# A change to a kernel

A Trainium2 kernel in Tile for eight cores. Each change is traced through the code before it is run; then its result is given, and at the end why.

## The inputs

From the reference program:

~~~python
D_MODEL = 1024
BATCH = 1
SEQ = 128
DEPTH = 2
DEC_BATCH = 1
DEC_SEQ = 1024
PAST_LEN = 256
GRID_W = 64
N_MIXERS = 2
N_GLA_LAYERS = (DEPTH + N_MIXERS - 1) // N_MIXERS
N_FNET_LAYERS = DEPTH // N_MIXERS
GLA_HEADS = 4
GLA_QK = D_MODEL // 2
GLA_V = D_MODEL
GLA_DK = GLA_QK // GLA_HEADS
GLA_DV = GLA_V // GLA_HEADS
GATE_RANK = 16
GATE_TAU = 16.0
CHUNK = 64
GLA_IN = 2 * GLA_QK + 2 * GLA_V + 2 * GATE_RANK
FNET_GROUPS = 4
FNET_GW = D_MODEL // FNET_GROUPS
FFN_DIM = 2816
CONV_W = 3
EPS = 1e-6
kernel_name = "hybrid_gla_fnet_diffusion_step"
_drawn_inputs = setup_float32
def setup_float32(seed: int = 0) -> dict:
    key = jax.random.key(0)
    ks = jax.random.split(key, 24)
    f32 = jnp.float32
    nrm = lambda k, shape, s: jax.random.normal(k, shape, f32) * s
    D = D_MODEL
    return {
        'x_prompt': nrm(ks[0], (BATCH, SEQ, D), 1.0),
        'x_sample': nrm(ks[1], (DEC_BATCH, DEC_SEQ, D), 1.0),
        'state_gla': nrm(ks[2], (DEC_BATCH, N_GLA_LAYERS, 2, GLA_HEADS, GLA_DK, GLA_DV), 0.5),
        'c': nrm(ks[3], (DEC_BATCH, D), 1.0),
        'c_ctx': nrm(ks[4], (D,), 1.0),
        'norm_mix_g': 1.0 + nrm(ks[5], (DEPTH, D), 0.02),
        'norm_ffn_g': 1.0 + nrm(ks[6], (DEPTH, D), 0.02),
        'w_mod': nrm(ks[7], (DEPTH, D, 6 * D), 0.5 * D ** -0.5),
        'b_mod': nrm(ks[8], (DEPTH, 6 * D), 0.02),
        'gla_w_in': nrm(ks[9], (N_GLA_LAYERS, D, GLA_IN), D ** -0.5),
        'gla_w_g2': nrm(ks[10], (N_GLA_LAYERS, 2, GATE_RANK, GLA_QK), GATE_RANK ** -0.5),
        'gla_b_g': nrm(ks[11], (N_GLA_LAYERS, 2, GLA_QK), 0.1),
        'gla_norm_g': 1.0 + nrm(ks[12], (N_GLA_LAYERS, GLA_DV), 0.02),
        'gla_w_o': nrm(ks[13], (N_GLA_LAYERS, GLA_V, D), GLA_V ** -0.5),
        'fnet_w_in': nrm(ks[14], (N_FNET_LAYERS, D, D), D ** -0.5),
        'fnet_w_o': nrm(ks[15], (N_FNET_LAYERS, D, D), D ** -0.5),
        'ffn_w_up': nrm(ks[16], (DEPTH, D, 2 * FFN_DIM), D ** -0.5),
        'ffn_conv_w': nrm(ks[17], (DEPTH, CONV_W, FFN_DIM), CONV_W ** -0.5),
        'ffn_conv_b': nrm(ks[18], (DEPTH, FFN_DIM), 0.02),
        'ffn_w_down': nrm(ks[19], (DEPTH, FFN_DIM, D), FFN_DIM ** -0.5),
        'final_norm_g': 1.0 + nrm(ks[20], (D,), 0.02),
    }
def setup_float32(seed=0):
    import zlib
    import numpy as np
    out = dict(_drawn_inputs(seed))
    spreads = {}
    factors = {'state_gla': 8.0,
     'norm_ffn_g': 7.225,
     'gla_norm_g': 8.0,
     'ffn_conv_b': 8.0,
     'final_norm_g': 2.946}
    for name, (base, spread) in spreads.items():
        noise = np.random.default_rng([zlib.crc32(name.encode()), seed]).standard_normal(out[name].shape)
        drawn = base * np.exp(spread * noise) if base else spread * noise
        out[name] = __import__('jax').numpy.asarray(drawn.astype(out[name].dtype))
    for name, factor in factors.items():
        out[name] = (out[name] * factor).astype(out[name].dtype)
    return out
def setup_inputs():
    return {k: jnp.asarray(v).astype(jnp.bfloat16) for k, v in setup_float32(0).items()}
~~~

## The kernel

This version passes the check below. Parts that the changes do not touch are left out, as marked.

~~~python
import numpy as np
import ml_dtypes
from concourse import bass, mybir
BF = mybir.dt.bfloat16
F32 = mybir.dt.float32
OP = mybir.AluOpType
AF = mybir.ActivationFunctionType
AX = mybir.AxisListType
ALL = [list(range(8))]
C8 = ("core_a", "core_b", "hbm")
T = 144
FB = [(0, 128), (128, 128), (256, 96)]
def input_shard_spec():
    return {
        "x_prompt": (None, C8, None),
        "x_sample": (None, C8, None),
        "state_gla": (None, None, None, ("core_a", "core_b"), None, "hbm"),
        "c": (None, C8),
        "c_ctx": (C8,),
        "w_mod": (None, C8, None),
        "ffn_conv_w": (None, None, C8),
        "ffn_conv_b": (None, C8),
        "ffn_w_down": (None, C8, None),
    }
# ... lines 25 to 31 left out
    sb = ((p[:, None] >= np.arange(16)[None, :]) & (p[:, None] < 16)).astype(np.float64)
# ... lines 33 to 50 left out
def kernel(tc, ins, outs):
    nc = tc.nc
    V, S, P, G = nc.vector, nc.scalar, nc.tensor, nc.gpsimd
    ET = mybir.EngineType
# ... lines 55 to 58 left out
    SYNC = mybir.DependencyInfo(mybir.DependencyClass.Sync, mybir.DependencyReason.DATA)
    with tc.sbuf_pool(name="sb", bufs=1) as sp, tc.psum_pool(name="ps", bufs=8) as pp, \
            tc.manual_schedule(engines={ET.PE, ET.Activation, ET.DVE, ET.SP}):
        def sb(shape, dt=BF, name=None, tag=None, bufs=1):
            return sp.tile(shape, dt, name=name, tag=tag or name, bufs=bufs)
        def ps(dt=F32):
            return pp.tile([128, 512 if dt == F32 else 1024], dt, name="ps", tag="ps")
        def ld(out, in_, eng=None, after=None):
            i = (eng or nc.sync).dma_start(out=out, in_=in_)
            if after is not None:
                tc.add_manual_dep(i.ins, after.ins.name, SYNC)
            return i
        chain = []
        st = {}
        def ldc(out, in_, n=3):
            i = ld(out, in_, after=chain[-n] if len(chain) >= n else None)
            chain.append(i)
            return i
        def coll(dst, src, pat, kind):
            with tc.collective(replica_groups=ALL, shared_outs=[dst], sems=1) as cc:
                (recv,) = cc.sems
                inc = cc.remote_dma_broadcast_einops(dst, src, remote_sem=recv, **{kind: pat})
                cc.wait_inc(recv, inc, acquire=[dst])
        def a2a(dst, src):
            coll(dst, src, "R p S f -> S p R f", "rearrange")
        def ag(dst, src):
            coll(dst, src, "R p f -> S p R f", "repeat")
        def TT(o, a, b, op):
            return V.tensor_tensor(o, a, b, op)
        NLE = "natural_log_exp_and_others"
        SIL = "silu_and_others"
# ... lines 90 to 96 left out
        wm0 = sb([128, 6144], BF, "wm0")
        wqk = sb([128, 8, 1056], BF, "wqk")
# ... lines 99 to 140 left out
        MOD = sb([128, 96, 2], F32, "MOD")
        BM = sb([128, 128], F32, "BM")
        BM2 = sb([128, 64], F32, "BM2")
        mp = sb([128, 96, 2], F32, "mp")
        mall = sb([128, 8, 112], F32, "mall")
        def mods_part(b0, b1, w, cs):
            p = ps()
            for b in range(b0, b1):
                P.matmul(p[:, (b - b0) * 2:(b - b0) * 2 + 2], w[:, (b % 48) * 128 - cs:(b % 48) * 128 + 128 - cs], sc[:], start=True, stop=True)
            return V.tensor_copy(mp[:, b0:b1, :].rearrange("p a b -> p (a b)"), p[:, 0:(b1 - b0) * 2])
        def mods_ag(b0, b1):
            n = (b1 - b0) * 2
            ag(mall[:, :, 0:n], mp[:, b0:b1, :].rearrange("p a b -> p (a b)"))
        def mods_sum(b0, b1):
            n = (b1 - b0) * 2
            mv = MOD[:, b0:b1, :].rearrange("p a b -> p (a b)")
            V.tensor_reduce(mv, mall[:, :, 0:n].rearrange("p r f -> p f r"), AX.X, OP.add)
            TT(MOD[:, b0:b1, :], MOD[:, b0:b1, :], BM[:, b0:b1].unsqueeze(2).to_broadcast([128, b1 - b0, 2]), OP.add)
# ... lines 159 to 183 left out
        S.activation(sqf[:, 0:1024], xl[:], AF.Square, accum_out=ssq[:, 0:1])
        V.scalar_tensor_tensor(xg0[:], xc[:], 1.0, xc[:], OP.mult, OP.mult, accum_out=ssq[0:16, 1:2])
        S.activation(rs0[:], ssq[:], AF.Ln, bias=epst[:], scale=1.0 / 1024)
        S.activation(rs0[:], rs0[:], AF.Exp, scale=-0.5)
        xnl = sb([128, 1024], BF, "xnl", tag="act", bufs=3)
        xnc = sb([16, 1024], BF, "xnc", tag="RS")
        V.tensor_scalar(xnl[:], xl[:], rs0[:, 0:1], None, OP.mult)
        V.tensor_scalar(xnc[:], xc[:], rs0[0:16, 1:2], None, OP.mult)
        pn0, pn1, pnc = ps(BF), ps(BF), ps(BF)
        for k in range(8):
# ... lines 194 to 201 left out
        def rstd_of(sqv, w, out, n=1024.0):
            p = ps()
            for k in range(8):
                P.matmul(p[:, 0:w], ones, sqv[:, k, :], start=(k == 0), stop=(k == 7))
            S.activation(out, p[:, 0:w], AF.Ln, bias=epst[:], scale=1.0 / n)
            S.activation(out, out, AF.Exp, scale=-0.5)
        def gain(l, j, goff):
            g = sb([128, 8, 2], F32, f"G{l}{j}")
            b0 = l * 48 + (j + 1) * 8
            V.scalar_tensor_tensor(g[:], MOD[:, b0:b0 + 8, :], 1.0, BM[:, goff:goff + 8].unsqueeze(2).to_broadcast([128, 8, 2]), OP.add, OP.mult)
            b1 = l * 48 + j * 8
            return g, MOD[:, b1:b1 + 8, :]
        mods_sum(0, 16)
        g, bb = gain(0, 0, 96)
        hT = sb([128, 8, T], BF, "h")
        for k in range(4):
            V.tensor_scalar(hT[:, k, 0:128], pn0[:, k * 128:(k + 1) * 128], g[:, k, 0:1], bb[:, k, 0:1], OP.mult, OP.add)
            S.activation(hT[:, 4 + k, 0:128], pn1[:, k * 128:(k + 1) * 128], AF.Identity, bias=bb[:, 4 + k, 0:1], scale=g[:, 4 + k, 0:1])
        hct = sb([128, 8, 16], F32, "hct", tag="Dc1")
        TT(hct[:], pnc[:, 0:128].rearrange("p (k t) -> p k t", k=8), g[:, :, 1:2].to_broadcast([128, 8, 16]), OP.mult)
        TT(hT[:, :, 128:144], hct[:], bb[:, :, 1:2].to_broadcast([128, 8, 16]), OP.add)
        def proj(w, c0, rhs, nb, evict, group=2, wd=T):
            for b in range(0, nb, group):
                p = ps()
                for i in range(group):
                    for k in range(8):
                        P.matmul(p[:, i * wd:(i + 1) * wd], w[:, k, c0 + (b + i) * 128:c0 + (b + i + 1) * 128], rhs(k), start=(k == 0), stop=(k == 7))
                evict(b, p)
        p = ps()
        for k in range(8):
            P.matmul(p[0:32, 0:T], wqk[:, k, 1024:1056], hT[:, k, :], start=(k == 0), stop=(k == 7))
        glr = sb([33, T], BF, "glr", tag="vrows")
        V.memset(glr[32:33, :], 1.0)
# ... lines 235 to 237 left out
        PP = sb([128, 2, 4 * T + 1], F32, "PP", tag="u")
        V.memset(PP[:, 0, 0:1], 0.0)
        V.memset(PP[:, 1, 0:1], 0.0)
        for z in range(2):
            for i0 in (0, 2):
                p = ps()
                for i in range(2):
                    s = z * 4 + i0 + i
                    P.matmul(p[:, i * T:(i + 1) * T], w2[:, s * 128:(s + 1) * 128], glr[:], start=True, stop=True)
                c0, c1 = (z * 4 + i0) * T, (z * 4 + i0 + 2) * T
                S.activation(gl_[:, c0:c1], p[:, 0:2 * T], AF.Abs)
                V.tensor_scalar(gm[:, c0:c1], p[:, 0:2 * T], 0.0, None, OP.min)
            zc = slice(z * 4 * T, (z + 1) * 4 * T)
            S.activation(gl_[:, zc], gl_[:, zc], AF.Exp, scale=-1.0)
            S.activation(gl_[:, zc], gl_[:, zc], AF.Ln, bias=1.0)
        qk = sb([128, 8, T], BF, "qk", tag="act", bufs=3)
        vT = G1[:, 0:1152].rearrange("p (a t) -> p a t", a=8)
        KS = G1[:, 1152:2176].rearrange("p (a t) -> p a t", a=8)
        kst = G1[:, 2176:3200].rearrange("p (a t) -> p a t", a=8)
        El = G1[:, 4224:5248].rearrange("p (a t) -> p a t", a=8)
        KSC = G1[:, 5248:5376].rearrange("p (a t) -> p a t", a=8)
        hk = lambda k: hT[:, k, :]
        f2 = lambda ap: ap.rearrange("p a t -> p (a t)")
        proj(wqk, 512, hk, 4, lambda b, p: S.copy(f2(qk[:, 4 + b:6 + b, :]), p[:, 0:2 * T]))
        DD1 = sb([128, 2, 8, 128], F32, "DD1", tag="HA")
        DD2 = sb([128, 2, 8, 128], F32, "DD2", tag="HB")
        D1, D2, Dd, Dl = DD1[:, 0], DD1[:, 1], DD2[:, 0], DD2[:, 1]
        Dc1 = sb([128, 8, 16], F32, "Dc1")
        Dc2 = sb([128, 8, 16], F32, "Dc2")
        dec = sb([128, 8, 2], F32, "dec")
        EAB = sb([128, 4, 8, 128], BF, "EAB", tag="yrB")
        E1, E2, Ep, Em = EAB[:, 0], EAB[:, 1], EAB[:, 2], EAB[:, 3]
        Ec1 = sb([128, 8, 16], BF, "Ec1")
        Ec2 = sb([128, 8, 16], BF, "Ec2")
        Ecd = sb([128, 8, 16], BF, "Ecd")
        QS = sb([128, 8, 128], BF, "QS", tag="act", bufs=3)
        W3 = sb([128, 3072], BF, "W3", tag="wd")
        QD, KD, XL = (W3[:, i * 1024:(i + 1) * 1024].rearrange("p (a t) -> p a t", a=8) for i in range(3))
        QC = sb([128, 8, 16], BF, "QC")
        KDC = sb([128, 8, 16], BF, "KDC")
        r16 = 1.0 / 16
        PSz = [PP[:, z, 0:576].rearrange("p (s t) -> p s t", t=T) for z in range(2)]
        PIz = [PP[:, z, 1:577].rearrange("p (s t) -> p s t", t=T) for z in range(2)]
        bc = lambda ap, n: ap.to_broadcast([128, 4, n])
        zsl = [slice(0, 4), slice(4, 8)]
        ql, kl = qk[:, 0:4, 0:128], qk[:, 4:8, 0:128]
        qc, kc = qk[:, 0:4, 128:144], qk[:, 4:8, 128:144]
        M_ = lambda o, a, b: TT(o, a, b, OP.mult)
        vt = sb([128, 1024], BF, "vt", tag="act", bufs=3)
        def vproj(b):
            p = ps()
            for i in range(2):
                for k in range(8):
                    P.matmul(p[:, i * T:(i + 1) * T], wv[:, k, (b + i) * 128:(b + i + 1) * 128], hT[:, k, :], start=(k == 0), stop=(k == 7))
            S.copy(f2(vT[:, b:2 + b, :]), p[:, 0:2 * T])
        def GD(z):
            zs, X, PS_, PI_ = zsl[z], (PIz if z == 0 else PSz)[z], PSz[z], PIz[z]
            GT = lambda o, a, b: G.tensor_tensor(o, a, b, OP.subtract)
            for i in range(2):
                GT(Dd[:, zs, 64 * i:64 * i + 64], X[:, :, 64 * i:64 * i + 64], bc(PI_[:, :, 64 * i + 31:64 * i + 32], 64))
            GT(Dl[:, zs, :], X[:, :, 0:128], bc(PI_[:, :, 63:64], 128))
            if z == 1:
                GT(D2[:, zs, :], X[:, :, 0:128], bc(PI_[:, :, 127:128], 128))
                GT(Dc2[:, zs, :], X[:, :, 128:144], bc(PI_[:, :, 143:144], 16))
            else:
                GT(D1[:, zs, :], X[:, :, 0:128], bc(PS_[:, :, 0:1], 128))
                GT(Dc1[:, zs, :], X[:, :, 128:144], bc(PS_[:, :, 128:129], 16))
        for z in range(2):
            zs, X, PS_, PI_ = zsl[z], (PIz if z == 0 else PSz)[z], PSz[z], PIz[z]
            zc = slice(z * 4 * T, (z + 1) * 4 * T)
            V.tensor_tensor_scan(PP[:, z, 1:577], gm[:, zc], gl_[:, zc], 0.0, OP.add, OP.subtract)
            if z == 0:
                TT(D2[:, zs, :], X[:, :, 0:128], bc(PI_[:, :, 127:128], 128), OP.subtract)
                TT(Dc2[:, zs, :], X[:, :, 128:144], bc(PI_[:, :, 143:144], 16), OP.subtract)
                vproj(0)
                S.activation(E2[:, zs, :], D2[:, zs, :], AF.Exp, scale=-r16)
                S.activation(Ec2[:, zs, :], Dc2[:, zs, :], AF.Exp, scale=-r16)
                GD(0)
                vproj(2)
                vproj(4)
            else:
                TT(D1[:, zs, :], X[:, :, 0:128], bc(PS_[:, :, 0:1], 128), OP.subtract)
                TT(Dc1[:, zs, :], X[:, :, 128:144], bc(PS_[:, :, 128:129], 16), OP.subtract)
                S.activation(E1[:, zs, :], D1[:, zs, :], AF.Exp, scale=r16)
                S.activation(Ec1[:, zs, :], Dc1[:, zs, :], AF.Exp, scale=r16)
                GD(1)
                vproj(6)
            TT(dec[:, zs, 0:1], PI_[:, :, 127:128], PS_[:, :, 0:1], OP.subtract)
            TT(dec[:, zs, 1:2], PI_[:, :, 143:144], PS_[:, :, 128:129], OP.subtract)
        S.activation(dec[:], dec[:], AF.Exp, scale=r16)
        M_(KS[:, 0:4, :], kl, E2[:, 0:4, :])
        M_(KSC[:, 0:4, :], kc, Ec2[:, 0:4, :])
        M_(KS[:, 4:8, :], kl, E1[:, 4:8, :])
        M_(KSC[:, 4:8, :], kc, Ec1[:, 4:8, :])
        pk = ps(BF)
        for s in range(8):
# ... lines 334 to 336 left out
        for b in range(8):
            P.transpose(pv[:, b * 128:(b + 1) * 128], vT[:, b, 0:128], ident)
        S.copy(vt[:], pv[:])
        pkc = ps(BF)
        for s in range(8):
            P.transpose(pkc[0:16, s * 128:(s + 1) * 128], KSC[:, s, :], ident)
        S.copy(f2(ksct[0:16]), pkc[0:16, :])
        pvc = ps(BF)
        for b in range(8):
# ... lines 346 to 348 left out
        UsL32, UsC32, UrL32, UrC32 = Us2[:, 0], Us2[:, 1], Ur2[:, 0], Ur2[:, 1]
        UsC, UrC, UsL, UrL = (t.bitcast(BF) for t in (UsC32, UrC32, UsL32, UrL32))
        decv = dec[:].rearrange("p (z h) c -> p h z c", z=2)
        for a in range(2):
            V.tensor_copy(UsL32[:, a:8:2, 128:130], decv[:, :, :, 0])
        for h in range(4):
            p = ps()
            for z in range(2):
                P.matmul(p[:, z * 256:(z + 1) * 256], kst[:, 4 * z + h, :], vt[:, h * 256:(h + 1) * 256], start=True, stop=True)
            o = UsL[:, 2 * h:2 * h + 2, 0:256].rearrange("p a (z d) -> p z a d", z=2)
            i = p[:].rearrange("p (z a d) -> p z a d", z=2, a=2)
            ev = (S.copy if h % 2 == 0 else V.tensor_copy)(o, i)
        a2a(UrL32, UsL32)
        for i, o in enumerate((0, 256, 512, 768)):
            chain.append(ld(wo[:, :, o:o + 256], wov[:, :, o:o + 256], after=ev if i < 2 else chain[-2]))
        S.copy(vct[0:16, :], pvc[0:16, :])
        for a in range(2):
            V.tensor_copy(UsC32[:, a:8:2, 128:130], decv[:, :, :, 1])
        for h in range(4):
            p = ps()
            for z in range(2):
                P.matmul(p[:, z * 256:(z + 1) * 256], ksct[:, 4 * z + h, :], vct[:, h * 256:(h + 1) * 256], start=True, stop=True)
            o = UsC[:, 2 * h:2 * h + 2, 0:256].rearrange("p a (z d) -> p z a d", z=2)
            i = p[:].rearrange("p (z a d) -> p z a d", z=2, a=2)
            (S.copy if h % 2 == 0 else V.tensor_copy)(o, i)
        a2a(UrC32, UsC32)
        proj(wqk, 0, hk, 4, lambda b, p: S.mul(f2(qk[:, b:2 + b, :]), p[:, 0:2 * T], 128.0 ** -0.5))
        rsb = []
        RS = sb([128, 8, T], BF, "RS")
        proj(wr, 0, hk, 8, lambda b, p: rsb.append(p))
        V.tensor_scalar(Dd, Dd, 640.0, -640.0, OP.min, OP.max)
        V.tensor_scalar(Dc1[:, 0:4, :], Dc1[:, 0:4, :], -1280.0, None, OP.max)
        V.tensor_scalar(Dc2[:, 4:8, :], Dc2[:, 4:8, :], 1280.0, None, OP.min)
        S.activation(E1[:, 0:4, :], D1[:, 0:4, :], AF.Exp, scale=r16)
        S.activation(E2[:, 4:8, :], D2[:, 4:8, :], AF.Exp, scale=-r16)
        S.activation(Ec1[:, 0:4, :], Dc1[:, 0:4, :], AF.Exp, scale=r16)
        S.activation(Ec2[:, 4:8, :], Dc2[:, 4:8, :], AF.Exp, scale=-r16)
        ShL = [sb([128, 9, 128], F32, f"ShL{i}", tag=("xg", "u")[i]) for i in range(2)]
        ShC = sb([128, 2, 9, 128], F32, "ShC", tag="ysA")
        Sh = [ShL[0], ShL[1], ShC[:, 0], ShC[:, 1]]
        SsLC = sb([128, 2, 8, 256], BF, "SsLC", tag="HA")
        SsL, SsC = SsLC[:, 0], SsLC[:, 1]
        Sall = sb([128, 2, 8, 256], BF, "Sall", tag="yrA")
        fin = sb([128, 256], BF, "fin")
        dcv = (UrL32[:, :, 128:130], UrC32[:, :, 128:130])
        V.tensor_copy(Sh[0][:, 0, :], s0[:, 0, :])
        V.tensor_copy(Sh[1][:, 8, :], s0[:, 1, :])
        S.copy(SsL[:, 0, 0:128], s0[:, 0, :])
        S.copy(SsL[:, 7, 128:256], s0[:, 1, :])
        def chain_step(ch, c):
            src, dst, u = (c, c + 1, c) if ch % 2 == 0 else (8 - c, 7 - c, 7 - c)
            V.scalar_tensor_tensor(Sh[ch][:, dst, :], Sh[ch][:, src, :], dcv[ch // 2][:, u, ch % 2:ch % 2 + 1], (UrL, UrC)[ch // 2][:, u, (ch % 2) * 128:(ch % 2) * 128 + 128], OP.mult, OP.add)
        c0 = 0
        for n in (3, 2, 2):
            for c in range(c0, c0 + n):
                for ch in range(2):
                    chain_step(ch, c)
            S.copy(SsL[:, c0 + 1:c0 + n + 1, 0:128], Sh[0][:, c0 + 1:c0 + n + 1, :])
            S.copy(SsL[:, 7 - c0 - n:7 - c0, 128:256], Sh[1][:, 8 - c0 - n:8 - c0, :])
            if c0 < 5:
                hs = slice(0, 64) if c0 == 0 else slice(64, 128)
                S.activation(El[:, :, hs], Dl[:, :, hs], AF.Exp, scale=-r16 if c0 == 0 else r16)
            c0 += n
        a2a(Sall[:, 0], SsL)
        S.activation(Ep, Dd, AF.Exp, scale=r16)
        S.activation(Em, Dd, AF.Exp, scale=-r16)
        S.activation(Ecd[:, 0:4, :], Dc1[:, 0:4, :], AF.Exp, scale=-r16)
        S.activation(Ecd[:, 4:8, :], Dc2[:, 4:8, :], AF.Exp, scale=r16)
        S.preload_act_table_set(SIL)
        for i in range(4):
            S.activation(f2(RS[:, 2 * i:2 * i + 2, :]), rsb[i][:, 0:2 * T], AF.Silu)
        S.preload_act_table_set(NLE)
        z0, z1 = zsl
        M_(QD[:, z0, :], ql, Ep[:, z0, :])
        M_(QD[:, z1, :], ql, Em[:, z1, :])
        M_(KD[:, z0, :], kl, Em[:, z0, :])
        M_(KD[:, z1, :], kl, Ep[:, z1, :])
        M_(XL[:, z0, 0:64], kl[:, :, 0:64], El[:, z0, 0:64])
        M_(XL[:, z0, 64:128], ql[:, :, 64:128], El[:, z0, 64:128])
        M_(XL[:, z1, 0:64], ql[:, :, 0:64], El[:, z1, 0:64])
        M_(XL[:, z1, 64:128], kl[:, :, 64:128], El[:, z1, 64:128])
        M_(QS[:, z0, :], ql, E1[:, z0, :])
        M_(QS[:, z1, :], ql, E2[:, z1, :])
        M_(QC[:, z0, :], qc, Ec1[:, z0, :])
        M_(QC[:, z1, :], qc, Ec2[:, z1, :])
        M_(KDC[:, z0, :], kc, Ecd[:, z0, :])
        M_(KDC[:, z1, :], kc, Ecd[:, z1, :])
        A = sb([128, 8, 128], BF, "A")
        Ac = sb([128, 8, 16], BF, "Ac")
        V.memset(Ac[:], 0.0)
        for z in range(2):
            p = ps()
            p1 = ps()
            for h in range(4):
                s = 4 * z + h
                P.matmul(p[:, h * 128:(h + 1) * 128], KD[:, s, :], QD[:, s, :], start=True, stop=True)
            for h in range(4):
                s = 4 * z + h
                P.matmul(p1[:, h * 64:(h + 1) * 64], XL[:, s, :], XL[:, s, 64:128] if z == 0 else XL[:, s, 0:64], start=True, stop=True)
            TT(A[:, 4 * z:4 * z + 4, :], p[:].rearrange("p (h t) -> p h t", h=4), mask[z].unsqueeze(1).to_broadcast([128, 4, 128]), OP.mult)
            pv = p1[:, 0:256].rearrange("p (h t) -> p h t", h=4)
            if z == 0:
                V.tensor_copy(A[0:64, 0:4, 64:128], pv[0:64])
            else:
                V.tensor_copy(A[64:128, 4:8, 0:64], pv[64:128])
        p = ps()
        for s in range(8):
            P.matmul(p[0:16, s * 16:(s + 1) * 16], KDC[:, s, :], QC[:, s, :], start=True, stop=True)
        for z in range(2):
            TT(Ac[0:16, 4 * z:4 * z + 4, :], p[0:16, 64 * z:64 * z + 64].rearrange("p (h t) -> p h t", h=4), mask16[z][0:16].unsqueeze(1).to_broadcast([16, 4, 16]), OP.mult)
        pt = ps(BF)
        P.transpose(pt[:, 0:10], vrows2[:], ident[0:10, 0:10])
        for b, (o, n) in enumerate(FB):
            P.transpose(pt[0:n, 10 + 8 * b:18 + 8 * b], cwr[:, o:o + n], ident[0:8, 0:8])
        V.tensor_copy(BM2[:, 0:26], pt[:, 0:26])
        V.tensor_copy(BM2[0:96, 26:34], pt[0:96, 26:34])
        for b in range(2):
            V.tensor_scalar(RS[:, b:8:2, :], RS[:, b:8:2, :], BM2[:, 8 + b:9 + b], None, OP.mult)
        mods_part(16, 40, wm0, 0)
        mods_ag(16, 40)
        V.memset(Sh[2][:, 0, :], 0.0)
        V.memset(Sh[3][:, 8, :], 0.0)
        for c in range(3):
            for ch in range(2, 4):
                chain_step(ch, c)
        def ctx_rest():
            for c in range(3, 8):
                for ch in range(2, 4):
                    chain_step(ch, c)
            S.copy(SsC[:, :, 0:128], Sh[2][:, 0:8, :])
            S.copy(SsC[:, :, 128:256], Sh[3][:, 1:9, :])
            a2a(Sall[:, 1], SsC)
            V.tensor_copy(fin[:, 0:128], Sh[2][:, 8, :])
            V.tensor_copy(fin[:, 128:256], Sh[3][:, 0, :])
            mods_sum(16, 40)
        SaL, SaC = Sall[:, 0], Sall[:, 1]
        og = sb([128, 8, T], BF, "og")
        osq = W3[:, 0:1152].rearrange("p (a t) -> p a t", a=8)
        xg2 = sb([128, 8, T], F32, "xg2", tag="xg")
        HALF = ((0, 64), (64, 80))
        def o_mm(hf):
            c0, w = HALF[hf]
            banks = []
            for b0 in ((0,) if hf == 0 else (0, 4)):
                nb = 8 if hf == 0 else 4
                p = ps()
                for bi in range(nb):
                    blk = b0 + bi
                    h = blk // 2
                    lo = bi * w
                    for z in range(2):
                        P.matmul(p[:, lo:lo + 64], vt[:, blk * 128:(blk + 1) * 128], A[:, 4 * z + h, c0:c0 + 64], start=(z == 0), stop=False)
                    for z in range(2):
                        P.matmul(p[:, lo:lo + 64], SaL[:, blk, z * 128:(z + 1) * 128], QS[:, 4 * z + h, c0:c0 + 64], start=False, stop=(z == 1))
                    if hf == 1:
                        for z in range(2):
                            P.matmul(p[:, lo + 64:lo + 80], vct[:, blk * 128:(blk + 1) * 128], Ac[:, 4 * z + h, :], start=(z == 0), stop=False)
                        for z in range(2):
                            P.matmul(p[:, lo + 64:lo + 80], SaC[:, blk, z * 128:(z + 1) * 128], QC[:, 4 * z + h, :], start=False, stop=(z == 1))
                pv = p[:, 0:nb * w].rearrange("p (b t) -> p b t", b=nb)
                banks.append((b0, nb, pv))
            return banks
        def o_post(hf, banks):
            c0, w = HALF[hf]
            for b0, nb, pv in banks:
                S.activation(osq[:, b0:b0 + nb, c0:c0 + w], pv, AF.Square)
            p = ps()
            orstd = sb([128, 4, 80], F32, "orstd")
            for h in range(4):
                for a in range(2):
                    P.matmul(p[:, h * w:(h + 1) * w], ones, osq[:, 2 * h + a, c0:c0 + w], start=(a == 0), stop=(a == 1))
            rv = orstd[:, :, 0:w]
            S.activation(rv, p[:, 0:4 * w].rearrange("p (h t) -> p h t", h=4), AF.Ln, bias=epst[:], scale=1.0 / 256)
            S.activation(rv, rv, AF.Exp, scale=-0.5)
            ot = sb([128, 8, 80], F32, "ot", tag="tmp")
            for b0, nb, pv in banks:
                for a in range(2):
                    TT(ot[:, b0 + a:b0 + nb:2, 0:w], pv[:, a:nb:2, :], orstd[:, b0 // 2:(b0 + nb) // 2, 0:w], OP.mult)
            TT(og[:, :, c0:c0 + w], ot[:, :, 0:w], RS[:, :, c0:c0 + w], OP.mult)
        def gadd(hf, d0, nd, pv, l, j):
            c0, w = HALF[hf]
            tmp = sb([128, 8, 80], F32, "tmp")
            gt = MOD[:, l * 48 + j * 8 + d0:l * 48 + j * 8 + d0 + nd, :]
            TT(tmp[:, 0:nd, 0:64], pv[:, :, 0:64], gt[:, :, 0:1].to_broadcast([128, nd, 64]), OP.mult)
            if hf == 1:
                TT(tmp[:, 0:nd, 64:80], pv[:, :, 64:80], gt[:, :, 1:2].to_broadcast([128, nd, 16]), OP.mult)
            xv = xT[:, d0:d0 + nd, c0:c0 + w]
            st["ev"] = TT(xv, tmp[:, 0:nd, 0:w], xv, OP.add)
            S.activation(sq[:, d0:d0 + nd, c0:c0 + w], xv, AF.Square)
        def proj_half(hf, w_, src, evict):
            c0, w = HALF[hf]
            for d0 in ((0,) if hf == 0 else (0, 4)):
                nd = 8 if hf == 0 else 4
                p = ps()
                for i in range(nd):
                    for k in range(8):
                        P.matmul(p[:, i * w:(i + 1) * w], w_[:, k, (d0 + i) * 128:(d0 + i + 1) * 128], src[:, k, c0:c0 + w] if src.shape[2] == T else src[:, k, :], start=(k == 0), stop=(k == 7))
                evict(d0, nd, p[:, 0:nd * w].rearrange("p (d t) -> p d t", d=nd))
        def scaled(hf, out, g, op=OP.mult):
            pass
        def norm_half(hf, gb, dst):
            c0, w = HALF[hf]
            g, bb = gb
            xgv = xg2[:, :, c0:c0 + w]
            TT(xgv[:, :, 0:64], xT[:, :, c0:c0 + 64], g[:, :, 0:1].to_broadcast([128, 8, 64]), OP.mult)
            if hf == 1:
                TT(xgv[:, :, 64:80], xT[:, :, 128:144], g[:, :, 1:2].to_broadcast([128, 8, 16]), OP.mult)
            rs = sb([128, T], F32, "rstd", bufs=2)
            rstd_of(sq[:, :, c0:c0 + w], w, rs[:, 0:w])
            TT(xgv, xgv, rs[:, 0:w].unsqueeze(1).to_broadcast([128, 8, w]), OP.mult)
            TT(dst[:, :, 0:64], xgv[:, :, 0:64], bb[:, :, 0:1].to_broadcast([128, 8, 64]), OP.add)
            if hf == 1:
                TT(dst[:, :, 64:80], xgv[:, :, 64:80], bb[:, :, 1:2].to_broadcast([128, 8, 16]), OP.add)
        hbuf = {}
        def hhalf(hf):
            return sb([128, 8, HALF[hf][1]], BF, f"h{'AB'[hf]}", tag=("vct", "hB")[hf])
        def ffn_in(hf, l, gb):
            hh = hhalf(hf)
            norm_half(hf, gb, hh)
            w = HALF[hf][1]
            H = sb([128, 8, 8 * w], BF, f"H{'AB'[hf]}", tag=f"H{'AB'[hf]}")
            ag(H[:], f2(hh[:]))
            return H[:].rearrange("p r (k t) -> p r k t", k=8)
        S.copy(xT[:, :, 0:128], px[:].rearrange("p (k t) -> p k t", k=8))
        o_post(0, o_mm(0))
        ctx_rest()
        proj_half(0, wo, og, lambda d0, nd, pv: gadd(0, d0, nd, pv, 0, 2))
        S.copy(xT[:, :, 128:144], pxc[:, 0:128].rearrange("p (k t) -> p k t", k=8))
        oB = o_mm(1)
        gb = {}
        def load_up(l, after=None):
            wu = sb([128, 8, 2, 352], BF, f"wu{l}", tag="wu")
            src = ins["ffn_w_up"][l].rearrange("(k p) n -> p k n", p=128)
            ld(wu[:, :, 0, :], src[:, :, bass.ds(pid * 352, 352)], after=after)
            ld(wu[:, :, 1, :], src[:, :, bass.ds(pid * 352 + 2816, 352)])
            return wu
        def load_down(l):
            wd = sb([128, 3, 1024], BF, f"wd{l}", tag="wd")
            ld(wd[:, 0:2, :], ins["ffn_w_down"][l, 0:256].rearrange("(b p) n -> p b n", p=128))
            ld(wd[0:96, 2, :], ins["ffn_w_down"][l, 256:352, :])
            return wd
        wu0 = load_up(0)
        gb0 = gain(0, 3, 112)
        HA0 = ffn_in(0, 0, gb0)
        o_post(1, oB)
        proj_half(1, wo, og, lambda d0, nd, pv: gadd(1, d0, nd, pv, 0, 2))
        HB0 = ffn_in(1, 0, gb0)
        S.preload_act_table_set(SIL)
        ld(wm0[:, 5120:6144], ins["w_mod"][0, :, 5120:6144])
        wd0 = load_down(0)
        gate = []
        epst2 = ssq[:, 0:1]
        def up_half(hf, l, wu, H, u):
            for b, (o, n) in enumerate(FB):
                cwv = lambda t: BM2[0:n, 10 + b * 8 + l * 3 + t:11 + b * 8 + l * 3 + t]
                cbv = BM2[0:n, 16 + b * 8 + l:17 + b * 8 + l]
                pr = []
                for w in range(2):
                    bk = [ps()] if hf == 0 else [ps(), ps()]
                    for k in range(8):
                        lw = wu[:, k, w, o:o + n]
                        if hf == 0:
                            P.matmul(bk[0][0:n, :], lw, H[:, :, k, :], start=(k == 0), stop=(k == 7))
                        else:
                            for i in range(2):
                                P.matmul(bk[i][0:n, 0:320], lw, H[:, 4 * i:4 * i + 4, k, :], start=(k == 0), stop=(k == 7))
                    pr.append(bk)
                if hf == 0 and b == 1:
                    gate.append(S.copy(epst2, epst[:]))
                act = sb([128, 8, 64], F32, "act", tag="act", bufs=3)
                sa = sb([128, 8, 80], BF, "sa", bufs=2)
                wt = HALF[hf][1]
                for i, pa in enumerate(pr[0]):
                    nr = 8 if hf == 0 else 4
                    src = pa[0:n, 0:nr * wt].rearrange("p (r t) -> p r t", t=wt)[:, :, 0:64]
                    dst = act[0:n, i * 4:i * 4 + nr, :]
                    S.activation(dst, src, AF.Identity, bias=cbv, scale=cwv(1))
                    V.scalar_tensor_tensor(dst[:, :, 1:64], src[:, :, 0:63], cwv(0), dst[:, :, 1:64], OP.mult, OP.add)
                    V.scalar_tensor_tensor(dst[:, :, 0:63], src[:, :, 1:64], cwv(2), dst[:, :, 0:63], OP.mult, OP.add)
                if hf == 1:
                    cb = sb([128, 130], F32, "cb")
                    actc = sb([128, 128], F32, "actc", tag="Dc1")
                    V.memset(cb[:, 0:130:129], 0.0)
                    for i, pa in enumerate(pr[0]):
                        S.copy(cb[0:n, 1 + 64 * i:65 + 64 * i].rearrange("p (r t) -> p r t", t=16), pa[0:n, 0:320].rearrange("p (r t) -> p r t", t=80)[:, :, 64:80])
                    S.activation(actc[0:n], cb[0:n, 1:129], AF.Identity, bias=cbv, scale=cwv(1))
                    V.scalar_tensor_tensor(actc[0:n], cb[0:n, 0:128], cwv(0), actc[0:n], OP.mult, OP.add)
                    V.scalar_tensor_tensor(actc[0:n], cb[0:n, 2:130], cwv(2), actc[0:n], OP.mult, OP.add)
                S.activation(sa[0:n, :, 0:64], act[0:n], AF.Silu)
                if hf == 1:
                    S.activation(sa[0:n, :, 64:80], actc[0:n].rearrange("p (r t) -> p r t", t=16), AF.Silu)
                for i, pg in enumerate(pr[1]):
                    nr = 8 if hf == 0 else 4
                    TT(u[0:n, b, i * 4:i * 4 + nr, :], sa[0:n, i * 4:i * 4 + nr, 0:wt], pg[0:n, 0:nr * wt].rearrange("p (r t) -> p r t", t=wt), OP.mult)
        def down_d(hf, wd, u, d, ys, dd, ei):
            wt = HALF[hf][1]
            for i in ((0,) if hf == 0 else (0, 1)):
                nr = 8 if hf == 0 else 4
                p = ps()
                for b, (o, n) in enumerate(FB):
                    P.matmul(p[:, 0:nr * wt], wd[0:n, b, d * 128:(d + 1) * 128], u[0:n, b, 4 * i:4 * i + nr, :].rearrange("p r t -> p (r t)"), start=(b == 0), stop=(b == 2))
                e = (S.copy if (ei + i) % 2 else V.tensor_copy)
                e(ys[:, 4 * i:4 * i + nr, dd * wt:(dd + 1) * wt], p[:, 0:nr * wt].rearrange("p (r t) -> p r t", t=wt))
        def sum_piece(hf, yr, d0, l):
            wt = HALF[hf][1]
            p = ps()
            for r in range(8):
                P.matmul(p[:, 0:4 * wt], ident, yr[:, r, :], start=(r == 0), stop=(r == 7))
            gadd(hf, d0, 4, p[:, 0:4 * wt].rearrange("p (d t) -> p d t", d=4), l, 5)
        def ffn(l, wu, wd, HA, HB, mid_up, mid_down, pre_sum, next_half):
            U = sb([128, 3456], BF, "u", tag="u")
            uA = U[:, 0:1536].rearrange("p (b r t) -> p b r t", b=3, r=8)
            uB = U[:, 1536:3456].rearrange("p (b r t) -> p b r t", b=3, r=8)
            up_half(0, l, wu, HA, uA)
            mid_up()
            up_half(1, l, wu, HB, uB)
            mid_down()
            Y = []
            for hf in range(2):
                nm = "AB"[hf]
                w4 = 4 * HALF[hf][1]
                YS = sb([128, 2, 8, w4], BF, f"YS{nm}", tag=f"ys{nm}")
                YR = sb([128, 2, 8, w4], BF, f"YR{nm}", tag=f"yr{nm}")
# ... lines 672 to 691 left out
            next_half(1)
        fw = sb([128, 8, 1024], BF, "fw", tag="wqk")
        fo = sb([128, 8, 1024], BF, "fo", tag="wo")
        tab = sb([128, 4, 2, 2, 512], BF, "tab", tag="wv")
        wm1 = sb([128, 6144], BF, "wm1", tag="wr")
        fall = sb([128, 8, 256], BF, "fall", tag="ysA")
        def mid_up0():
            ld(wm1[:], ins["w_mod"][1], after=gate[0])
            ld(fw[:], ins["fnet_w_in"][0].rearrange("(k p) n -> p k n", p=128))
            ld(tab[:].rearrange("p a b c d -> p (a b c d)"), big_d[:, :])
            ld(cst[:, 544:1824], small_d[:, 544:1824])
            ag(fall[:], fin[:])
            for z in range(2):
                for h in range(4):
                    ld(outs[2][0, 0, z, h].rearrange("k (a d) -> k a d", a=2), fall[:, 2 * h:2 * h + 2, z * 128:(z + 1) * 128])
        def mid_down0():
            mods_part(40, 48, wm0, 0)
            mods_part(48, 96, wm1, 0)
            mods_ag(40, 96)
        def pre_sum0():
            mods_sum(40, 96)
            st["gb"] = gain(1, 0, 104)
            st["gb2"] = gain(1, 3, 120)
        ur = sb([128, 8, T], BF, "ur", tag="og")
        def fnet_in(hf):
            hh = hhalf(hf)
            norm_half(hf, st["gb"], hh)
            c0, w = HALF[hf]
            u_ = sb([128, 8, w], BF, f"us{hf}", tag=("h", "orstd")[hf])
            evs = []
            proj_half(hf, fw, hh, lambda d0, nd, pv: evs.append(S.copy(u_[:, d0:d0 + nd, :], pv)))
            if hf == 1:
                fov = ins["fnet_w_o"][0].rearrange("(k p) n -> p k n", p=128)
                for i in range(2):
                    ld(fo[:, :, 512 * i:512 * i + 512], fov[:, :, 512 * i:512 * i + 512], after=evs[-1])
            a2a(ur[:, :, c0:c0 + w], u_[:])
        ffn(0, wu0, wd0, HA0, HB0, mid_up0, mid_down0, pre_sum0, fnet_in)
        uc = sb([128, 128], BF, "uc", tag="QC")
        V.tensor_copy(uc[:].rearrange("p (r t) -> p r t", t=16), ur[:, :, 128:144])
        pt = ps(BF)
# ... lines 732 to 735 left out
        uab = sb([128, 2, 512], BF, "uab", tag="A")
        uct = sb([128, 128], BF, "uct", tag="KDC")
        uhi = sb([128, 512], BF, "uhi", tag="tmp")
        S.copy(uhi[:], pt[:, 512:1024])
        TT(uab[:, 0, :], pt[:, 0:512], uhi[:], OP.add)
        TT(uab[:, 1, :], pt[:, 0:512], uhi[:], OP.subtract)
        S.copy(uct[:], pt2[:, 0:128])
        VS0 = sb([128, 8, 2, 64], BF, "VS0", tag="ysA")
        VS1 = sb([128, 8, 2, 80], BF, "VS1", tag="ysB")
# ... lines 745 to 751 left out
        for par, VS, VR in ((0, VS0, VR0), (1, VS1, VR1)):
            for cs_ in range(2):
                p = ps()
                for t in range(4):
                    P.matmul(p[:], uab[:, par, t * 128:(t + 1) * 128], tab[:, t, par, cs_, :], start=(t == 0), stop=(t == 3))
                ev = (V.tensor_copy if cs_ else S.copy)(VS[:, :, cs_, 0:64], p[:].rearrange("p (r t) -> p r t", t=64))
            a2a(f3(VR[:]), f3(VS[:]))
        wu1 = load_up(1, ev)
        wd1 = load_down(1)
        fT = sb([128, 8, T], BF, "fT", tag="RS")
        for par, VR in ((0, VR0), (1, VR1)):
            w = 64 if par == 0 else 80
            for g0 in ((0,) if par == 0 else (0, 2)):
# ... lines 765 to 773 left out
                pv = p[:, 0:2 * ng * w].rearrange("p (b t) -> p b t", t=w)
                (S.copy if par == 0 or g0 else V.tensor_copy)(fT[:, 2 * g0:2 * g0 + 2 * ng, par:128:2], pv[:, :, 0:64])
                if par:
                    S.copy(fT[:, 2 * g0:2 * g0 + 2 * ng, 128:144], pv[:, :, 64:80])
        proj_half(0, fo, fT, lambda d0, nd, pv: gadd(0, d0, nd, pv, 1, 2))
        HA1 = ffn_in(0, 1, st["gb2"])
        proj_half(1, fo, fT, lambda d0, nd, pv: gadd(1, d0, nd, pv, 1, 2))
        HB1 = ffn_in(1, 1, st["gb2"])
        S.preload_act_table_set(SIL)
        def final(hf):
            c0, w = HALF[hf]
            yT = sb([128, 8, w], BF, f"yT{hf}", tag=("vct", "hB")[hf])
            xgv = xg2[:, :, c0:c0 + w]
            TT(xgv, xT[:, :, c0:c0 + w], BM2[:, 0:8].unsqueeze(2).to_broadcast([128, 8, w]), OP.mult)
            rs = sb([128, T], F32, "rstd", bufs=2)
            rstd_of(sq[:, :, c0:c0 + w], w, rs[:, 0:w])
# ... lines 790 to 804 left out
~~~

## The check

Each version is built for the chip and then run in the instruction-level simulator with its race detector on. The run must end, and the outputs must be finite and agree with the reference within bounds. A version can fail by a data race, a semaphore race, a deadlock, NaN or inf, wrong values, a read of memory that it has not written, or a refusal by the build. The simulator fills memory that was never written with NaN and refuses most reads of bytes that still belong to an earlier tile. Tile gives a tile its slot at its first write; tiles of one tag take their slots in the order in which the code first writes them, while other ready work may be reordered; a deadlock over slots is found when the kernel is built.

## Change 1, to the kernel above

~~~diff
--- before.py
+++ after.py
@@ -376,17 +376,16 @@
         rsb = []
         RS = sb([128, 8, T], BF, "RS")
         proj(wr, 0, hk, 8, lambda b, p: rsb.append(p))
+        mods_part(16, 40, wm0, 0)
         V.tensor_scalar(Dd, Dd, 640.0, -640.0, OP.min, OP.max)
         V.tensor_scalar(Dc1[:, 0:4, :], Dc1[:, 0:4, :], -1280.0, None, OP.max)
         V.tensor_scalar(Dc2[:, 4:8, :], Dc2[:, 4:8, :], 1280.0, None, OP.min)
-        S.activation(E1[:, 0:4, :], D1[:, 0:4, :], AF.Exp, scale=r16)
-        S.activation(E2[:, 4:8, :], D2[:, 4:8, :], AF.Exp, scale=-r16)
-        S.activation(Ec1[:, 0:4, :], Dc1[:, 0:4, :], AF.Exp, scale=r16)
-        S.activation(Ec2[:, 4:8, :], Dc2[:, 4:8, :], AF.Exp, scale=-r16)
+        S.activation(Ep, Dd, AF.Exp, scale=r16)
+        S.activation(Em, Dd, AF.Exp, scale=-r16)
         ShL = [sb([128, 9, 128], F32, f"ShL{i}", tag=("xg", "u")[i]) for i in range(2)]
         ShC = sb([128, 2, 9, 128], F32, "ShC", tag="ysA")
         Sh = [ShL[0], ShL[1], ShC[:, 0], ShC[:, 1]]
-        SsLC = sb([128, 2, 8, 256], BF, "SsLC", tag="HA")
+        SsLC = sb([128, 2, 8, 256], BF, "SsLC", tag="wqk")
         SsL, SsC = SsLC[:, 0], SsLC[:, 1]
         Sall = sb([128, 2, 8, 256], BF, "Sall", tag="yrA")
         fin = sb([128, 256], BF, "fin")
@@ -395,9 +394,9 @@
         V.tensor_copy(Sh[1][:, 8, :], s0[:, 1, :])
         S.copy(SsL[:, 0, 0:128], s0[:, 0, :])
         S.copy(SsL[:, 7, 128:256], s0[:, 1, :])
-        def chain_step(ch, c):
+        def chain_step(ch, c, eng=V):
             src, dst, u = (c, c + 1, c) if ch % 2 == 0 else (8 - c, 7 - c, 7 - c)
-            V.scalar_tensor_tensor(Sh[ch][:, dst, :], Sh[ch][:, src, :], dcv[ch // 2][:, u, ch % 2:ch % 2 + 1], (UrL, UrC)[ch // 2][:, u, (ch % 2) * 128:(ch % 2) * 128 + 128], OP.mult, OP.add)
+            eng.scalar_tensor_tensor(Sh[ch][:, dst, :], Sh[ch][:, src, :], dcv[ch // 2][:, u, ch % 2:ch % 2 + 1], (UrL, UrC)[ch // 2][:, u, (ch % 2) * 128:(ch % 2) * 128 + 128], OP.mult, OP.add)
         c0 = 0
         for n in (3, 2, 2):
             for c in range(c0, c0 + n):
@@ -410,8 +409,11 @@
                 S.activation(El[:, :, hs], Dl[:, :, hs], AF.Exp, scale=-r16 if c0 == 0 else r16)
             c0 += n
         a2a(Sall[:, 0], SsL)
-        S.activation(Ep, Dd, AF.Exp, scale=r16)
-        S.activation(Em, Dd, AF.Exp, scale=-r16)
+        mods_ag(16, 40)
+        S.activation(E1[:, 0:4, :], D1[:, 0:4, :], AF.Exp, scale=r16)
+        S.activation(E2[:, 4:8, :], D2[:, 4:8, :], AF.Exp, scale=-r16)
+        S.activation(Ec1[:, 0:4, :], Dc1[:, 0:4, :], AF.Exp, scale=r16)
+        S.activation(Ec2[:, 4:8, :], Dc2[:, 4:8, :], AF.Exp, scale=-r16)
         S.activation(Ecd[:, 0:4, :], Dc1[:, 0:4, :], AF.Exp, scale=-r16)
         S.activation(Ecd[:, 4:8, :], Dc2[:, 4:8, :], AF.Exp, scale=r16)
         S.preload_act_table_set(SIL)
@@ -427,12 +429,14 @@
         M_(XL[:, z0, 64:128], ql[:, :, 64:128], El[:, z0, 64:128])
         M_(XL[:, z1, 0:64], ql[:, :, 0:64], El[:, z1, 0:64])
         M_(XL[:, z1, 64:128], kl[:, :, 64:128], El[:, z1, 64:128])
-        M_(QS[:, z0, :], ql, E1[:, z0, :])
-        M_(QS[:, z1, :], ql, E2[:, z1, :])
-        M_(QC[:, z0, :], qc, Ec1[:, z0, :])
-        M_(QC[:, z1, :], qc, Ec2[:, z1, :])
-        M_(KDC[:, z0, :], kc, Ecd[:, z0, :])
-        M_(KDC[:, z1, :], kc, Ecd[:, z1, :])
+        V.memset(Sh[2][:, 0, :], 0.0)
+        V.memset(Sh[3][:, 8, :], 0.0)
+        def ctx_chain(c0, c1):
+            for c in range(c0, c1):
+                for ch in range(2, 4):
+                    chain_step(ch, c)
+            S.copy(SsC[:, c0:c1, 0:128], Sh[2][:, c0:c1, :])
+            S.copy(SsC[:, 8 - c1:8 - c0, 128:256], Sh[3][:, 9 - c1:9 - c0, :])
         A = sb([128, 8, 128], BF, "A")
         Ac = sb([128, 8, 16], BF, "Ac")
         V.memset(Ac[:], 0.0)
@@ -451,6 +455,12 @@
                 V.tensor_copy(A[0:64, 0:4, 64:128], pv[0:64])
             else:
                 V.tensor_copy(A[64:128, 4:8, 0:64], pv[64:128])
+        M_(QS[:, z0, :], ql, E1[:, z0, :])
+        M_(QS[:, z1, :], ql, E2[:, z1, :])
+        M_(QC[:, z0, :], qc, Ec1[:, z0, :])
+        M_(QC[:, z1, :], qc, Ec2[:, z1, :])
+        M_(KDC[:, z0, :], kc, Ecd[:, z0, :])
+        M_(KDC[:, z1, :], kc, Ecd[:, z1, :])
         p = ps()
         for s in range(8):
             P.matmul(p[0:16, s * 16:(s + 1) * 16], KDC[:, s, :], QC[:, s, :], start=True, stop=True)
@@ -464,23 +474,12 @@
         V.tensor_copy(BM2[0:96, 26:34], pt[0:96, 26:34])
         for b in range(2):
             V.tensor_scalar(RS[:, b:8:2, :], RS[:, b:8:2, :], BM2[:, 8 + b:9 + b], None, OP.mult)
-        mods_part(16, 40, wm0, 0)
-        mods_ag(16, 40)
-        V.memset(Sh[2][:, 0, :], 0.0)
-        V.memset(Sh[3][:, 8, :], 0.0)
-        for c in range(3):
-            for ch in range(2, 4):
-                chain_step(ch, c)
+        ctx_chain(0, 4)
         def ctx_rest():
-            for c in range(3, 8):
-                for ch in range(2, 4):
-                    chain_step(ch, c)
-            S.copy(SsC[:, :, 0:128], Sh[2][:, 0:8, :])
-            S.copy(SsC[:, :, 128:256], Sh[3][:, 1:9, :])
+            ctx_chain(4, 8)
             a2a(Sall[:, 1], SsC)
-            V.tensor_copy(fin[:, 0:128], Sh[2][:, 8, :])
-            V.tensor_copy(fin[:, 128:256], Sh[3][:, 0, :])
-            mods_sum(16, 40)
+            S.copy(fin[:, 0:128], Sh[2][:, 8, :])
+            S.copy(fin[:, 128:256], Sh[3][:, 0, :])
         SaL, SaC = Sall[:, 0], Sall[:, 1]
         og = sb([128, 8, T], BF, "og")
         osq = W3[:, 0:1152].rearrange("p (a t) -> p a t", a=8)
@@ -537,8 +536,8 @@
             S.activation(sq[:, d0:d0 + nd, c0:c0 + w], xv, AF.Square)
         def proj_half(hf, w_, src, evict):
             c0, w = HALF[hf]
-            for d0 in ((0,) if hf == 0 else (0, 4)):
-                nd = 8 if hf == 0 else 4
+            for d0 in (0, 4):
+                nd = 4
                 p = ps()
                 for i in range(nd):
                     for k in range(8):
@@ -571,10 +570,10 @@
             return H[:].rearrange("p r (k t) -> p r k t", k=8)
         S.copy(xT[:, :, 0:128], px[:].rearrange("p (k t) -> p k t", k=8))
         o_post(0, o_mm(0))
+        mods_sum(16, 40)
         ctx_rest()
         proj_half(0, wo, og, lambda d0, nd, pv: gadd(0, d0, nd, pv, 0, 2))
         S.copy(xT[:, :, 128:144], pxc[:, 0:128].rearrange("p (k t) -> p k t", k=8))
-        oB = o_mm(1)
         gb = {}
         def load_up(l, after=None):
             wu = sb([128, 8, 2, 352], BF, f"wu{l}", tag="wu")
@@ -590,6 +589,7 @@
         wu0 = load_up(0)
         gb0 = gain(0, 3, 112)
         HA0 = ffn_in(0, 0, gb0)
+        oB = o_mm(1)
         o_post(1, oB)
         proj_half(1, wo, og, lambda d0, nd, pv: gadd(1, d0, nd, pv, 0, 2))
         HB0 = ffn_in(1, 0, gb0)
~~~

### Trace

1. The diff, hunk by hunk.
 - `mods_part(16, 40, wm0, 0)` moves to just after `proj(wr, ...)`: one "ps" bank, and `mp[:, 16:40]`.
 - The exps of `Ep`/`Em` move up. Those of E1[0:4], E2[4:8], Ec1, Ec2 move below `a2a(Sall[:, 0], SsL)`.
 - `SsLC` changes tag from "HA" to "wqk". `chain_step` gains `eng=V`.
 - `mods_ag(16, 40)` moves up behind the first state exchange.
 - The memsets of Sh[2][0] and Sh[3][8] move up. `ctx_chain(c0, c1)` is new. The QS, QC and KDC products move below the A loop.
 - `ctx_chain(0, 4)` and `ctx_chain(4, 8)` replace 3 + 5 steps and whole copies. The `fin` copies go to S. `mods_sum(16, 40)` moves before `ctx_rest()`.
 - `proj_half` always uses two groups of 4.
 - `oB = o_mm(1)` moves from before `load_up` to after `HA0 = ffn_in(0, 0, gb0)`.

2. Banks at the moved `mods_part`. `rsb.append(p)` for b = 0, 2, 4, 6 keeps 4 banks until the Silu reads. `px` and `pxc` are held until the xT copies, so 6 are live. The q banks are released by `S.mul`, and those of the Us products by their copies. `mods_part` takes a seventh of 8. Its 24 blocks write columns 0:2, 2:4, ..., 46:48, each with start=True. The clearing of bits over the bank does no harm, because no column is added to twice. V then copies 48 columns to `mp[:, 16:40]`.

3. Its operands. The columns of wm0 run from 16·128 = 2048 to 5120. The only printed later load is `wm0[:, 5120:6144]`, which is disjoint. The earlier wm0 loads are in omitted lines, but all omitted lines up to here come before line 348 or so, hence before the move. `sc` served the earlier mods group. V waits here for PE to finish `proj(wr)`. PE in turn needs banks freed by S and V instructions that precede, so no circle forms.

4. Does moving E1 and its companions read data that has been replaced? D1 and D2 live in DD1, tag "HA". The old SsLC would have claimed that slot at `S.copy(SsL[:, 0, 0:128], ...)`, while the E1 exps now come later on the same S queue. The retag removes that conflict: "HA" now goes from DD1 to HA0, which is first written by the `ag` in `ffn_in`, after those exps. Dd and Dl stay in "HB" as before. Ep/Em still follow the V clamp of Dd. Ec1 and Ec2 still follow the clamps of Dc1 and Dc2.

5. SsLC in "wqk". SsLC is 2·8·256·2 = 8192 bytes, wqk 8·1056·2 = 16896, so the slot does not grow. The last reader of wqk is `proj(wqk, 0, ...)`, before SsLC's first write in the code. The next holder is `fw`, loaded in `mid_up0`, after `a2a(Sall[:, 1], SsC)` has been traced. Order of first writes: wqk, SsLC, fw.

6. `ctx_chain` by hand. Trip (0,4): Sh[2] gets slots 1..4 and Sh[3] gets 7, 6, 5, 4. The copies are SsC[0:4] from Sh[2][0:4], and SsC[4:8] from Sh[3][5:9]. Slot 8 is the memset, and 5..7 are written. Trip (4,8): Sh[2] gets 5..8 and Sh[3] gets 3..0. The copies are SsC[4:8] from Sh[2][4:8], and SsC[0:4] from Sh[3][1:5]. The old rule was SsC[j] = Sh[3][j+1]; j = 0 gives 1 and j = 7 gives 8, so it agrees. All 8 slots of both halves are filled before the exchange. `fin` reads Sh[2][8] and Sh[3][0], both written at c = 7. All `chain_step` calls still use V.

7. The collective order. Before: UrL, UrC, Sall0, mods_ag, Sall1. After: the same. `mall` columns 0:48 are rewritten by `mods_ag(16, 40)` only after `mods_sum(0, 16)` in the code, and `mods_sum(16, 40)` still precedes `mods_ag(40, 96)`. With `mods_sum` earlier on V, V waits for the gather, whose senders send `mp`, written long before; `ctx_rest` on V is not one of its inputs. MOD[16:40] is ready before `gadd(0, ..., 0, 2)` reads 16:24 and before `gain(0, 3, 112)` reads 24:40.

8. Moved products. QC and KDC are first read by `P.matmul(p[0:16, ...], KDC[:, s, :], QC[:, s, :])`, directly below their new place. QS is first read in `o_mm(0)`. In the "act" tag (3 slots), vt is still written before QS, so the order is unchanged. Of the products, the A loop needs only KD, QD and XL.

9. `proj_half` with d0 in (0, 4) for hf = 0: 4·64 = 256 columns per bank. `gadd` takes `tmp[:, 0:4, 0:64]` and `xT[:, d0:d0+4, 0:64]`. `fnet_in` writes `u_[:, d0:d0+4, :]`. Both groups together cover all 8 blocks.

10. `o_mm(1)` after `ffn_in(0)`. `hhalf(0)` uses tag "vct", and `o_mm(1)` reads `vct[:, blk * 128:...]`. The declaration of vct is in omitted lines; its name suggests that tag, with one slot. The write `TT(dst[:, :, 0:64], ...)` into hA then precedes, in the code, the last readers of vct. Is this a stale read or a deadlock? A release depends on all accessors of vct, so hA's first write waits for `o_mm(1)`, and the old bytes are safe.

11. Does that wait close a circle? On PE, between `proj_half(0)` and `o_mm(1)` stand only the `rstd_of` matmuls. They read `sq`, written by S after `gadd`, and do not need hA. `o_mm(1)` needs A, Ac, QS, QC, vt (all earlier on V or S), vct (last written by an earlier S.copy), SaL from `a2a(Sall[:, 0], SsL)` and SaC from `a2a(Sall[:, 1], SsC)` (inputs from V and S ahead of hA), and two banks. The px and pxc copies on S stand before `ffn_in`, and the `rstd` bank is freed by the Ln on S, so banks are free. Nothing there waits for hA. V stands at hA, PE proceeds through `o_mm(1)`, vct is released, and V goes on. The `ag` of hA comes behind the Sall1 exchange in the code and is not an input of `o_mm(1)`. Orders are fixed per engine, so PE may run past the blocked V write; the wait costs time only.

12. Other tags that pass the moved `o_mm(1)`: `xg2` ("xg") follows ShL0; `wu` is loaded at the same place and names nothing that `o_mm` is known to read; `wd0`, which shares "wd" with W3 and osq, is loaded after `o_post(1, oB)`. The "tmp" order becomes ot, tmp, tmp, ot, tmp, tmp, all on V in code order. `o_post(1)` needs RS, og and osq, none of which is replaced by then.

13. Weighing. Indices, coverage and bank counts close. The riskiest new access is the vct read by `o_mm(1)` behind the first write of hA in the same slot. It is closed by the release waiting on all accessors, together with the PE queue holding nothing before `o_mm(1)` that needs hA. A build-time slot deadlock would be the first failure if that order were treated more strictly. The forecast is that the version passes.

Verdict before the run: it passes the check (chance of passing: 77 in 100).

### Result

The version passed the check.

## Why change 1 passed

A near version deadlocked:

~~~text
concourse.bass_interp.DeadlockException: Deadlock detected!
Tile wu0_956 (needed by I-957, InstDMACopy from kernel.py::67) is waiting for a slot of tag 'wu' of pool 'sb' (bufs=1); all of that tag's slots are held by G1_128.
Tile SsLC_688 (needed by I-693, InstTensorCopy from kernel.py::395) is waiting for a slot of tag 'HA' of pool 'sb' (bufs=1); all of that tag's slots are held by DD1_344.
If the tiles on a line above must be live at the same time, raise bufs= for their tag or give some of them another tag.
Core 0, ins I-694, InstTensorCopy from kernel.py::396 deadlocked waiting for instruction I-693, InstTensorCopy from kernel.py::395 to start in instruction I-694
[cut]
~~~

From that version to this one:

~~~diff
--- before.py
+++ after.py
@@ -386,5 +386,5 @@
         ShC = sb([128, 2, 9, 128], F32, "ShC", tag="ysA")
         Sh = [ShL[0], ShL[1], ShC[:, 0], ShC[:, 1]]
-        SsLC = sb([128, 2, 8, 256], BF, "SsLC", tag="HA")
+        SsLC = sb([128, 2, 8, 256], BF, "SsLC", tag="wqk")
         SsL, SsC = SsLC[:, 0], SsLC[:, 1]
         Sall = sb([128, 2, 8, 256], BF, "Sall", tag="yrA")
~~~

The place most easily broken is the slot of tag "HA". The change moves the exps that read `D1` and `D2` (both halves of `DD1`, tag "HA") below `a2a(Sall[:, 0], SsL)`, while `S.copy(SsL[:, 0, 0:128], s0[:, 0, :])` stays earlier on the same engine. `manual_schedule` lists Activation, so S issues in code order.

With `SsLC` still on "HA", the near version's message gives the result: SsLC_688, needed by I-693, waits for the slot held by DD1_344, and I-694 waits for I-693 to start. The readers that would release `DD1`, the moved `E1` and `E2` exps, stand behind I-693 on S, so the circle cannot open. The line on G1_128 and tag 'wu' is likely a consequence of the stopped S.

The retag to "wqk" prevents it. wqk's last printed reader is `proj(wqk, 0, hk, 4, ...)`, whose S.mul evictions stand ahead of the SsL copies on S. `DD1` can now stay live until its late exps, and the next holder of "HA" is `HA0`.

In the kernel before the change the exps of `D1` and `D2` stood ahead of the SsL copies, which protected the shared tag. The rule comes from the message and the code: with bufs=1, a first write waits for the slot's readers, and a reader behind it on one in-order engine never runs.

On a chip. No chip run of this version is shown, and a pass in the simulator leaves that open.

The trace in hindsight. Step 4 decided it: it saw that the old `SsLC` would claim the slot of `DD1` ahead of the moved exps, and that the retag removes the conflict. Step 5 supplied the other half, that "wqk" is free by then; its 8192 and 16896 bytes recount. Step 13 ranked the `vct` read in `o_mm(1)` as riskiest, but the near run shows the "HA" slot was the line the retag had to keep right. Steps 10 and 11 rested on the left-out declaration of vct, step 2 on those of `px` and `pxc`; the pass leaves no deadlock, stale read or bank shortage there.

To carry over. When readers of a tile are moved later on an in-order engine, check whether another tile of the same tag with too few slots is first written earlier on that engine; if so, retag it or move its first write too.
